# A change to a kernel

A Trainium2 kernel in Tile. Each change is traced through the code before it is run; then its result is given, and at the end why.

## The inputs

From the reference program:

~~~python
D_MODEL = 1024
BATCH = 1
SEQ = 256
DEPTH = 2
HEAD_DIM = 64
DIL_PAIRS = ((128, 1), (512, 4), (2048, 16))
N_DIL_GROUPS = len(DIL_PAIRS)
DIL_HEADS_PER_GROUP = 4
DIL_HEADS = N_DIL_GROUPS * DIL_HEADS_PER_GROUP
SB_HEADS = 4
DIL_WIDTH = DIL_HEADS * HEAD_DIM
SB_WIDTH = SB_HEADS * HEAD_DIM
DIL_OUT_WIDTH = DIL_HEADS_PER_GROUP * HEAD_DIM
N_BRANCHES = 2
IN_COLS = 3 * DIL_WIDTH + 3 * SB_WIDTH + N_BRANCHES * D_MODEL
D_FF = 2816
CONV_WIDTH = 3
ROPE_THETA = 500000.0
ROPE_DIM = HEAD_DIM // 4
Q_BLOCK = 128
NORM_EPS = 1e-5
MAX_POS_OFFSET = 4096
MASK_VALUE = -1e30
DEPTH_2 = 1
D_MIX = D_MODEL
GDN_WIDTH = D_MIX // 2
GDN_HEAD_DIM = 128
GDN_HEADS = GDN_WIDTH // GDN_HEAD_DIM
GDN_CHUNK = 64
LRU_WIDTH = D_MIX - GDN_WIDTH
LRU_BLOCKS = 8
LRU_BLOCK_DIM = LRU_WIDTH // LRU_BLOCKS
LRU_C = 8.0
CONV_WIDTH_2 = 4
D_FF_2 = 4 * D_MODEL
EPS = 1e-6
SPLIT_SIZES = (3 * GDN_WIDTH, GDN_WIDTH, GDN_HEADS, GDN_HEADS, LRU_WIDTH, LRU_WIDTH)
IN_COLS_2 = sum(SPLIT_SIZES)
def setup_inputs(seed=0):
    out = dict(first_inputs(seed))
    for name, value in second_inputs(seed + 1).items():
        if name != "x":
            out[name + "_2"] = value
    return out
def setup_inputs(seed=0):
    import zlib
    import numpy as np
    out = dict(_drawn_inputs(seed))
    spreads = {}
    factors = {'conv_b': 3.338,
     'norm_mix_w_2': 3.584,
     'gdn_norm_w_2': 18.183,
     'lru_conv_b_2': 10.263,
     'lru_gate_a_b_2': 200.0,
     'lru_gate_x_b_2': 64.0,
     'norm_mlp_w_2': 11.406,
     'final_norm_w_2': 21.888}
    for name, (base, spread) in spreads.items():
        noise = np.random.default_rng([zlib.crc32(name.encode()), seed]).standard_normal(out[name].shape)
        drawn = base * np.exp(spread * noise) if base else spread * noise
        out[name] = __import__('jax').numpy.asarray(drawn.astype(out[name].dtype))
    for name, factor in factors.items():
        out[name] = (out[name] * factor).astype(out[name].dtype)
    return out
~~~

## The kernel

This version passes the check below. Parts that the changes do not touch are left out, as marked.

~~~python
import math
from contextlib import ExitStack
import numpy as np
import concourse.bass as bass
import concourse.tile as tile
from concourse import mybir
F32 = mybir.dt.float32
F32R = mybir.dt.float32r
BF = mybir.dt.bfloat16
I32 = mybir.dt.int32
AF = mybir.ActivationFunctionType
OP = mybir.AluOpType
PSUM = bass.MemoryType.PSUM
P = 128
T = 256
KB = 8
L = 2
NFF = 22
NUP = 11
# ... lines 20 to 33 left out
VOFF, NV = _vec_layout()
# ... lines 35 to 39 left out
BUFS = {"a": 2, "ps": 4, "g": 4}
COFF = {"ident": 0, "ones": 128, "perm": 256, "gt": 384}
NCST = 512
def kernel_body(tc, I, O, tap=lambda *a: None, upto=99):
    nc = tc.nc
    V, S, PE, G = nc.vector, nc.scalar, nc.tensor, nc.gpsimd
    ctx = ExitStack()
    with ctx:
        cst = ctx.enter_context(tc.tile_pool(name="cst", bufs=1))
        rawp = ctx.enter_context(tc.tile_pool(name="raw", bufs=3))
        hip = ctx.enter_context(tc.tile_pool(name="hi", bufs=7))
        lop = ctx.enter_context(tc.tile_pool(name="lo", bufs=7))
# ... lines 52 to 68 stand in the diff
        gtm = cf[:, 384:512]
        def vc(name, j=0, n=1):
            o = VOFF[name][0] + j
            return vec[:, o:o + n]
# ... lines 73 to 81 stand in the diff
                lo = lop.tile([P, 1024], F32R, name="wl")
                S.activation(h, raw[:, j:j + 1024], AF.Copy)
# ... lines 84 to 104 stand in the diff
            for kb in range(KB):
                wh, wl = w(kb)
                for t in range(2):
                    c = slice(128 * t, 128 * t + 128)
                    o = ps[t]
                    PE.matmul(o, xh[:, kb, c], wh, start=kb == 0, stop=False, skip_group_check=True)
                    PE.matmul(o, xl[:, kb, c], wh, start=False, stop=False, skip_group_check=True)
                    PE.matmul(o, xh[:, kb, c], wl, start=False, stop=kb == KB - 1, skip_group_check=True)
            return ps
        class Norm:
            def __init__(self, tag="acc"):
                self.acc = nrm.tile([P, 2, T], F32, name="acc", tag=tag, bufs=1)
# ... lines 117 to 129 left out
        def rsqrt_cols(v, n):
            yi = nrm.tile([P, n], I32, name="yi", tag="yi", bufs=2)
            y = nrm.tile([P, n], F32, name="y", tag="y", bufs=4)
            t = nrm.tile([P, n], F32, name="t", tag="yt", bufs=2)
            V.tensor_scalar(yi, v.bitcast(I32), 1, None, op0=OP.arith_shift_right)
            V.tensor_scalar(yi, yi, -1.0, float(0x5f3759df), op0=OP.mult, op1=OP.add)
            cur = yi.bitcast(F32)
            for _ in range(3):
                V.scalar_tensor_tensor(t, cur, 1.0, cur, op0=OP.mult, op1=OP.mult)
                V.scalar_tensor_tensor(t, t, -0.5, v, op0=OP.mult, op1=OP.mult)
# ... lines 140 to 168 stand in the diff
        def split(h, lo, src):
            S.activation(h, src, AF.Copy)
            V.tensor_tensor(lo, src, h.bitcast(F32), op=OP.subtract)
# ... lines 172 to 188 stand in the diff
            V.tensor_scalar(a, a, vc("inv_freq"), None, op0=OP.mult)
            V.tensor_scalar(k, a, 1.0 / (2 * math.pi), 12582912.0, op0=OP.mult, op1=OP.add)
            V.tensor_scalar(k, k, -12582912.0, None, op0=OP.add)
# ... lines 192 to 194 left out
            for c in (c1, c2, c3):
# ... lines 196 to 206 stand in the diff
        x = [x]
        def gate_chunk(l, c, Gt, xh, xl, rb2):
            ps = mm_feat(chunk_w(I["w_in"][l, 6 + c]), xh, xl)
            for j in range(2):
                V.tensor_tensor(Gt[:, j], ps[j], rb2, op=OP.mult)
        def layer1(l, xh, xl, nm):
            with tc.tile_pool(name="gt", bufs=1) as gt:
# ... lines 214 to 216 left out
                yB = gt.tile([P, 2, T], F32R, name="yBh")
# ... lines 218 to 224 stand in the diff
                    skT = at.tile([P, 2, 2, T], F32, name="skT")
                    vt = at.tile([P, 2, 1024], F32, name="vt")
                    G.memset(kT[0:64, :, 1], 0.0)
                    G.memset(kT[64:128, :, 0], 0.0)
                    G.memset(skT[0:64, :, 1], 0.0)
# ... lines 230 to 243 stand in the diff
                            S.activation(q0, ps[j], AF.Copy)
                            pp = aps.tile([P, 2, T], F32, name="pp", tag="a", bufs=2)
                            PE.matmul(pp, perm, q0, start=True, stop=True)
# ... lines 247 to 250 left out
                            if mb < 6:
                                V.tensor_tensor(qT[:, mb:mb + 2], t1, t2, op=OP.add)
                            else:
# ... lines 254 to 275 stand in the diff
                                     bufs=2 if t == 0 else 1)
                        for h in range(4):
                            PE.matmul(z[:, h], sqT[:, h // 2, 128 * t:128 * t + 128],
# ... lines 279 to 308 stand in the diff
                        for h2 in range(2):
                            h = 2 * m + h2
                            r = slice(64 * h2, 64 * h2 + 64)
# ... lines 312 to 320 left out
                    for h in range(4):
                        p0 = at.tile([P, 3, T], F32, name="p0", tag="p0", bufs=2)
                        p1 = at.tile([P, 3, 128], F32, name="p1", tag="p1", bufs=2)
                        for t in range(2):
# ... lines 325 to 327 left out
                            for g in range(3):
                                hd = 4 * g + h
                                PE.matmul(s_[:, g], qT[:, hd // 2, 128 * t:128 * t + 128],
                                          kT[:, hd // 2, hd % 2, 0:n],
                                          start=True, stop=True,
                                          skip_group_check=True)
                            sm = at.tile([P, 3, n], F32, name="sm", tag="t4", bufs=4)
                            st = at.tile([P, 4], F32, name="st", tag="st", bufs=4)
# ... lines 336 to 342 stand in the diff
                            for s in range(t + 1):
                                pT = aps.tile([P, 3, 128], F32, name="pT", tag="a", bufs=2)
# ... lines 345 to 369 left out
                    tap(f"yB{l}", yB)
                with tc.tile_pool(name="mx", bufs=1, reuse_waits="tile") as mx, \
                        tc.tile_pool(name="mps", bufs=2, space=PSUM, reuse_waits="tile") as mps:
# ... lines 373 to 382 stand in the diff
                    ml = mx.tile([P, KB, T], F32R, name="ml")
                    for m in range(KB):
# ... lines 385 to 396 left out
                    for c in range(2):
                        w = chunk_w(I["w_out"][l, c])
                        ps = mm_feat(w, mh, ml)
                        residual(ps, 4 * c, nm, nxh, nxl, "norm_ffn", l * 8)
            tap(f"xm{l}", x[0])
# ... lines 402 to 411 stand in the diff
                        for kb in range(2):
# ... lines 413 to 421 stand in the diff
                    y = ff.tile([P, 2, T], F32, name="cy")
                    for j in range(2):
                        f = l * 66 + (2 * c + j) * 3
                        S.activation(y[:, j], au[:, j, 2:], AF.Identity, scale=vc("conv_w", f + 2),
                                     bias=vc("conv_b", l * 22 + 2 * c + j))
# ... lines 427 to 443 stand in the diff
                    for j in range(4):
                        residual_pair(acc[j], 2 * j, nm, xh, xl, "norm_mix", (l + 1) * 8)
# ... lines 446 to 457 left out
        def residual(ps, m, nm, nxh, nxl, gain, o):
            for j in range(2):
                residual_pair(ps[j], m + 2 * j, nm, nxh, nxl, gain, o)
# ... lines 461 to 468 left out
        V.tensor_tensor(g12, vc("norm_final", 0, 8), vc("norm_mix_w_2", 0, 8), op=OP.mult)
# ... lines 470 to 475 left out
        def conv4(src, name, i, bias, out):
            o = 4 * i
            S.activation(out, src[:, 3:], AF.Identity, scale=vc(name, o + 3), bias=bias)
            for k in range(3):
                V.scalar_tensor_tensor(out, src[:, k:k + T], vc(name, o + k), out, op0=OP.mult, op1=OP.add)
        def rsqrt_wide(pool, ps, scale, eps, tags=("rv", "ry", "rt")):
            v = pool.tile([P, 512], F32, name="rv", tag=tags[0])
# ... lines 483 to 490 stand in the diff
            return y
        with tc.tile_pool(name="pp", bufs=1) as pp, \
                tc.tile_pool(name="gps", bufs=4, space=PSUM, reuse_waits="tile") as gps:
            def bank(shape):
                return gps.tile(shape, F32, name="g", tag="g", bufs=4)
# ... lines 496 to 501 left out
            wbh = pp.tile([P, 64], F32R, name="wbh")
            wbl = pp.tile([P, 64], F32R, name="wbl")
            split(wbh, wbl, wba)
# ... lines 505 to 524 stand in the diff
            mh = pp.tile([P, KB, T], F32R, name="mh")
            ml = pp.tile([P, KB, T], F32R, name="ml")
            zs = pp.tile([P, 4, T], F32, name="zs")
            sc = pp.tile([P, 64], F32, name="sc")
            beta = sc[:, 0:8].rearrange("p (b h) -> p b h", b=2)
            gneg = sc[:, 8:16].rearrange("p (b h) -> p b h", b=2)
            sp8 = sc[:, 16:20]
# ... lines 532 to 546 stand in the diff
                        V.tensor_tensor(pad[:, :, 3:], ps[j], rb2, op=OP.mult)
# ... lines 548 to 556 stand in the diff
                s12 = sc[:, 24:36]
                V.tensor_tensor(s12[:, 0:8].rearrange("p (b h) -> p b h", b=2), pt[:, :, 4:8],
                                vc("dt_bias", 0, 4)[:, None, :].to_broadcast([P, 2, 4]), op=OP.add)
# ... lines 560 to 568 stand in the diff
                V.tensor_tensor(lw, lw, u, op=OP.subtract)
                V.scalar_tensor_tensor(lw, s12, 0.0, lw, op0=OP.max, op1=OP.add)
# ... lines 571 to 580 stand in the diff
                for i in range(4):
# ... lines 582 to 593 left out
                Em = g1.tile([P, 4, 384], F32, name="Em")
                for h in range(4):
                    d = bank([P, 384])
                    for b in range(2):
                        lg = g1.tile([P, P], F32, name="lg", tag="lg", bufs=4)
                        V.tensor_scalar(lg, gtm, gneg[:, b, h:h + 1], None, op0=OP.mult)
                        if b == 0:
                            PE.matmul(d[:, 0:256], lg, incl, start=True, stop=False, skip_group_check=True)
                            PE.matmul(d[:, 128:256], gneg[:, 1, h:h + 1].to_broadcast([P, P]),
                                      incl[:, 0:128], start=False, stop=True, skip_group_check=True)
# ... lines 604 to 610 stand in the diff
                tap("Em", Em)
# ... lines 612 to 627 left out
            with tc.tile_pool(name="g2", bufs=1, reuse_waits="tile") as g2:
# ... lines 629 to 641 left out
                for n in range(1, 7):
                    for b in range(2):
                        dg = NP_[:, :, 256 * b:256 * b + 128]
                        py = bank([P, 4, P])
                        for h in range(4):
                            PE.matmul(py[:, h], dg[:, h], W[b][:, h], start=True, stop=True,
                                      skip_group_check=True)
                        Y = g2.tile([P, 4, P], F32, name="Y", tag="Y" + "ab"[b])
# ... lines 650 to 664 stand in the diff
                for b in range(2):
                    pu = bank([P, 4, P])
# ... lines 667 to 670 left out
                    if b == 0:
# ... lines 672 to 678 left out
                        V.tensor_tensor(R, VV[:, 1], px, op=OP.subtract)
                    V.tensor_tensor(ut, pu, beta[:, b, :, None].to_broadcast([P, 4, P]), op=OP.mult)
# ... lines 681 to 686 stand in the diff
                    V.memset(pad[:, :, 0:3], 0.0)
                    V.tensor_tensor(pad[:, :, 3:], ps[j], rb2, op=OP.mult)
# ... lines 689 to 693 left out
                for j, bn in enumerate(("lru_gate_a_b_2", "lru_gate_x_b_2")):
                    g_ = g2.tile([P, 4, T], F32, name=f"lg{j}")
                    for i in range(2):
                        pg = bank([P, 2, T])
                        for k in range(2):
# ... lines 699 to 705 stand in the diff
                gel = g2.tile([P, 4, T], F32, name="gel")
                for j in range(2):
                    V.tensor_tensor(gel[:, 2 * j:2 * j + 2], ps[j], rb2, op=OP.mult)
                ps = mm_feat(chunk_w(I["w_in_2"][5]), xh, xl)
# ... lines 710 to 730 stand in the diff
                        h = 2 * j + i
                        PE.matmul(po[:, i], U[0][:, h], AT[:, h, 0:256], start=True, stop=False,
# ... lines 733 to 740 left out
                    PE.matmul(ps, ones, sq, start=True, stop=True)
                    y = rsqrt_wide(g2, ps, 1.0 / 128, 1e-6, ("Ya", "ry", "Yb"))
# ... lines 743 to 773 stand in the diff
                    t_ = ff.tile([P, 2, T], F32, name="t_")
# ... lines 775 to 790 stand in the diff
                nc.sync.dma_start(O["out"][:, m], y)
# ... lines 792 to 828 left out
    vec = np.zeros((P, NV), f)
# ... lines 830 to 856 left out
    cf = np.zeros((P, NCST), f)
# ... lines 858 to 893 left out
    I = {k: nc.dram_tensor(f"in_{k}", v.shape, mybir.dt.from_np(v.dtype), kind="ExternalInput").ap()
         for k, v in arrays.items()}
# ... lines 896 to 901 left out
~~~

## The check

Each version is built for the chip and then run in the instruction-level simulator with its race detector on. The run must end, and the outputs must be finite and agree with the reference within bounds. A version can fail by a data race, a semaphore race, a deadlock, NaN or inf, wrong values, a read of memory that it has not written, or a refusal by the build. The simulator fills memory that was never written with NaN and refuses most reads of bytes that still belong to an earlier tile. Tile gives a tile its slot at its first write; tiles of one tag take their slots in the order in which the code first writes them, while other ready work may be reordered; a deadlock over slots is found when the kernel is built.

## Change 1, to the kernel above

~~~diff
--- before.py
+++ after.py
@@ -52,17 +52,16 @@
         xp = ctx.enter_context(tc.tile_pool(name="xp", bufs=1))
         nrm = ctx.enter_context(tc.tile_pool(name="nrm", bufs=1))
         mm = ctx.enter_context(tc.tile_pool(name="mm", bufs=4, space=PSUM))
+        D = nc.sync
         vec = cst.tile([P, NV], F32, name="vec")
-        S.dma_start(vec, I["vec"])
         x = xp.tile([P, KB, T], F32, name="x")
-        for j in range(2):
-            S.dma_start(x[:, 4 * j:4 * j + 4], I["xT"][:, 4 * j:4 * j + 4])
         cf = cst.tile([P, NCST], F32, name="cf")
-        S.dma_start(cf, I["cf"])
         b1 = ctx.enter_context(ExitStack())
         cst1 = b1.enter_context(tc.tile_pool(name="cst1", bufs=1))
         msk = cst1.tile([P, NM], BF, name="msk")
-        S.dma_start(msk, I["msk"])
+        pos_i = cst1.tile([P, T], I32, name="pos_i")
+        S.dma_start(vec[:, 0:8], I["vec"][:, 0:8])
+        D.dma_start(x[:, 0:2], I["xT"][:, 0:2])
         ident = cf[:, 0:128]
         ones = cf[:, 128:256]
         perm = cf[:, 256:384]
@@ -73,9 +72,28 @@
         def mk(name):
             o, w = MOFF[name]
             return msk[:, o:o + w]
-        def unit(ap):
+        NOSYNC = mybir.DependencyInfo(mybir.DependencyClass.NoSync, mybir.DependencyReason.DATA)
+        cur = {"load": None, "ops": []}
+        def act_set(name):
+            p = S.preload_act_table_set(name)
+            for i in cur["ops"]:
+                tc.add_manual_dep(p.ins, i.ins.name, NOSYNC, reason="tables")
+            cur["load"], cur["ops"] = p, []
+        def act(*a, **k):
+            i = S.activation(*a, **k)
+            tc.add_manual_dep(i.ins, cur["load"].ins.name, NOSYNC, reason="tables")
+            cur["ops"].append(i)
+            return i
+        act_set("silu_and_others")
+        def load(ap, pieces=1, between=()):
             raw = rawp.tile([P, 2048], F32, name="raw")
-            nc.sync.dma_start(raw, ap)
+            n = 2048 // pieces
+            for j in range(pieces):
+                D.dma_start(raw[:, n * j:n * j + n], ap[:, n * j:n * j + n])
+                if between:
+                    between.pop(0)()
+            return raw
+        def convert(raw):
             out = []
             for j in range(0, 2048, 1024):
                 h = hip.tile([P, 1024], F32R, name="wh")
@@ -84,21 +102,31 @@
                 V.tensor_tensor(lo, raw[:, j:j + 1024], h.bitcast(F32), op=OP.subtract)
                 out.append((h, lo))
             return out
+        def unit(ap):
+            return convert(load(ap))
+        def cols512(us):
+            return lambda kb: tuple(u[:, 512 * (kb % 2):512 * (kb % 2) + 512] for u in us[kb // 2])
         def chunk_w(ap):
-            us = unit(ap[:, 0:2048]) + unit(ap[:, 2048:4096])
-            return lambda kb: tuple(u[:, 512 * (kb % 2):512 * (kb % 2) + 512] for u in us[kb // 2])
+            return cols512(unit(ap[:, 0:2048]) + unit(ap[:, 2048:4096]))
         def three(out, wh, wl, xh, xl, start, stop):
             PE.matmul(out, wh, xh, start=start, stop=False, skip_group_check=True)
             PE.matmul(out, wh, xl, start=False, stop=False, skip_group_check=True)
             PE.matmul(out, wl, xh, start=False, stop=stop, skip_group_check=True)
-        def mm_feat(w, xh, xl):
-            ps = [mm.tile([P, 2, T], F32, name="ps", tag="ps", bufs=4) for _ in range(2)]
-            for kb in range(KB):
+        def banks2():
+            return [mm.tile([P, 2, T], F32, name="ps", tag="ps", bufs=4) for _ in range(2)]
+        def mm_part(ps, w, xh, xl, kbs, first_kb, last_kb):
+            for kb in kbs:
                 wh, wl = w(kb)
                 for m in range(4):
                     c = slice(128 * m, 128 * m + 128)
                     three(ps[m // 2][:, m % 2], wh[:, c], wl[:, c], xh[:, kb], xl[:, kb],
-                          kb == 0 and m % 2 == 0, kb == KB - 1)
+                          kb == first_kb and m % 2 == 0, kb == last_kb)
+        def mm_feat(w, xh, xl, mid=None):
+            ps = banks2()
+            mm_part(ps, w, xh, xl, range(0, 4), 0, 7)
+            if mid is not None:
+                mid()
+            mm_part(ps, w, xh, xl, range(4, 8), 0, 7)
             return ps
         def mm_tok(w, xh, xl):
             ps = [mm.tile([P, 512], F32, name="ps", tag="ps", bufs=4) for _ in range(2)]
@@ -140,29 +168,27 @@
                 V.scalar_tensor_tensor(y, t, 1.5, cur, op0=OP.add, op1=OP.mult)
                 cur = y
             return y
-        def bcast_cols(cols, pool, tag):
-            b = pool.tile([P, 512], F32, name="bc", tag=tag, bufs=BUFS[tag])
+        def mean_cols(nm, eps, bank):
+            a = nm.acc[:, 0]
+            V.tensor_tensor(a, a, nm.acc[:, 1], op=OP.add)
+            ps = bank()
             for h in range(2):
-                PE.matmul(b[:, 128 * h:128 * h + 128], cols[:, h:h + 1].to_broadcast([P, P]), ident,
-                          start=h == 0, stop=True, skip_group_check=True)
-            return b[:, 0:T]
-        def mean_cols(acc, eps, pool, tag):
-            ps = pool.tile([P, 512], F32, name="mc", tag=tag, bufs=BUFS[tag])
-            for h in range(2):
-                for j in range(2):
-                    PE.matmul(ps[:, 128 * h:128 * h + 128], acc[:, j, 128 * h:128 * h + 128], ones,
-                              start=h == 0 and j == 0, stop=j == 1, skip_group_check=True)
+                PE.matmul(ps[:, 128 * h:128 * h + 128], a[:, 128 * h:128 * h + 128], ones,
+                          start=True, stop=True, skip_group_check=True)
             v = nrm.tile([P, 2], F32, name="v", tag="v", bufs=2)
             V.tensor_scalar(v, ps.rearrange("p (h c) -> p h c", h=4)[:, 0:2, 0], 1.0 / 1024, eps,
                             op0=OP.mult, op1=OP.add)
             return v
-        def rstd(acc, eps, pool, tag):
-            v = mean_cols(acc, eps, pool, tag)
-            col = rsqrt_cols(v, 2)
-            b = bcast_cols(col, pool, tag)
+        def rstd_cols(nm, eps, bank):
+            return rsqrt_cols(mean_cols(nm, eps, bank), 2)
+        def rows(cols, bank):
+            b = bank()
+            for h in range(2):
+                PE.matmul(b[:, 128 * h:128 * h + 128], cols[:, h:h + 1].to_broadcast([P, P]), ident,
+                          start=True, stop=True, skip_group_check=True)
             rb = nrm.tile([P, T], F32, name="rb", tag="rb", bufs=2)
-            V.tensor_copy(rb, b)
-            return col, rb
+            V.tensor_copy(rb, b[:, 0:T])
+            return rb
         def split_scaled(h, lo, src, gain):
             S.activation(h, src, AF.Copy, scale=gain)
             V.scalar_tensor_tensor(lo, src, gain, h.bitcast(F32), op0=OP.mult, op1=OP.subtract)
@@ -172,17 +198,33 @@
         def new_x():
             return (xp.tile([P, KB, T], F32R, name="xh", tag="xh"),
                     xp.tile([P, KB, T], F32R, name="xl", tag="xl"))
+        wz = cst.tile([P, 512], BF, name="wz")
+        V.memset(wz, 0.0)
+        wps = mm.tile([P, 512], F32, name="wps", tag="ps", bufs=4)
+        for _ in range(9):
+            PE.matmul(wps, wz[:, 0:128], wz, start=True, stop=True)
+        def rest():
+            D.dma_start(cf, I["cf"])
+            D.dma_start(vec[:, 8:], I["vec"][:, 8:])
+            D.dma_start(pos_i, I["pos"].to_broadcast([P, T]))
+            D.dma_start(msk, I["msk"])
+        first = [lambda j=j: D.dma_start(x[:, 2 * j:2 * j + 2], I["xT"][:, 2 * j:2 * j + 2])
+                 for j in range(1, 4)] + [rest]
+        raws = [load(I["w_in"][0, 3, :, 2048 * j:2048 * j + 2048], 2, first) for j in range(2)]
         xh, xl = new_x()
         nm = Norm()
+        w_first = []
         for j in range(4):
             for m in (2 * j, 2 * j + 1):
                 split_scaled(xh[:, m], xl[:, m], x[:, m], vc("norm_mix", m))
+            if j % 2 == 0:
+                w_first += convert(raws[j // 2])
+        w_first = cols512(w_first)
+        for j in range(4):
             nm.add(x[:, 2 * j:2 * j + 2])
         cosT = cst1.tile([P, T], F32, name="cosT")
         sinT = cst1.tile([P, T], F32, name="sinT")
         with tc.tile_pool(name="rt", bufs=1) as rt:
-            pos_i = rt.tile([P, T], I32, name="pos_i")
-            S.dma_start(pos_i, I["pos"].to_broadcast([P, T]))
             a = rt.tile([P, T], F32, name="a")
             k = rt.tile([P, T], F32, name="k")
             V.tensor_copy(a, pos_i)
@@ -196,11 +238,11 @@
                 V.scalar_tensor_tensor(a, k, -c, a, op0=OP.mult, op1=OP.add)
             lim = 3.1415925
             V.tensor_scalar(a, a, lim, -lim, op0=OP.min, op1=OP.max)
-            S.activation(sinT, a, AF.Sin)
+            act(sinT, a, AF.Sin)
             V.tensor_scalar(k, a, -1.0, None, op0=OP.mult)
             V.tensor_tensor(k, k, a, op=OP.max)
             V.tensor_scalar(k, k, -1.0, math.pi / 2, op0=OP.mult, op1=OP.add)
-            S.activation(cosT, k, AF.Sin)
+            act(cosT, k, AF.Sin)
             V.tensor_scalar(sinT, sinT, vc("sgn"), None, op0=OP.mult)
             V.tensor_scalar(cosT, cosT, -1.0, None, op0=OP.add)
             V.tensor_scalar(cosT, cosT, vc("rope"), 1.0, op0=OP.mult, op1=OP.add)
@@ -218,7 +260,7 @@
                 yBl = gt.tile([P, 2, T], F32R, name="yBl")
                 with tc.tile_pool(name="at", bufs=1, reuse_waits="tile") as at, \
                         tc.tile_pool(name="aps", bufs=1, space=PSUM, reuse_waits="tile") as aps:
-                    col, rb = rstd(nm.acc, 1e-5, aps, "a")
+                    ab = lambda: aps.tile([P, 512], F32, name="ab", tag="a", bufs=2)
                     qT = at.tile([P, 6, T], F32, name="qT")
                     kT = at.tile([P, 6, 2, T], F32, name="kT")
                     sqT = at.tile([P, 2, T], F32, name="sqT")
@@ -230,14 +272,9 @@
                     G.memset(skT[64:128, :, 0], 0.0)
                     cosR = at.tile([P, T], F32, name="cosR")
                     sinR = at.tile([P, T], F32, name="sinR")
-                    V.tensor_tensor(cosR, cosT, rb, op=OP.mult)
-                    V.tensor_tensor(sinR, sinT, rb, op=OP.mult)
                     cb = cosR[:, None, :].to_broadcast([P, 2, T])
                     sb = sinR[:, None, :].to_broadcast([P, 2, T])
-                    rb2 = rb[:, None, :].to_broadcast([P, 2, T])
-                    for c in range(3):
-                        w = chunk_w(I["w_in"][l, c])
-                        ps = mm_feat(w, xh, xl)
+                    def rope(c, ps):
                         for j in range(2):
                             mb = 4 * c + 2 * j
                             q0 = at.tile([P, 2, T], F32, name="q0", tag="t4", bufs=4)
@@ -254,22 +291,24 @@
                                 for h in range(2):
                                     r = slice(64 * h, 64 * h + 64)
                                     V.tensor_tensor(kT[r, mb - 6:mb - 4, h], t1[r], t2[r], op=OP.add)
-                    w = chunk_w(I["w_in"][l, 3])
-                    ps = mm_feat(w, xh, xl)
-                    V.scalar_tensor_tensor(sqT, ps[0], 0.125, rb2, op0=OP.mult, op1=OP.mult)
-                    for h in range(2):
-                        r = slice(64 * h, 64 * h + 64)
-                        V.tensor_tensor(skT[r, :, h], ps[1][r], rb2[r], op=OP.mult)
-                    for c in range(2):
-                        w = chunk_w(I["w_in"][l, 4 + c])
-                        ps = mm_tok(w, xh, xl)
+                    def vals(c, ps):
                         for t in range(2):
                             S.activation(vt[:, t, 512 * c:512 * c + 512], ps[t], AF.Copy,
                                          scale=col[:, t:t + 1])
-                    tap(f"qT{l}", qT)
-                    tap(f"kT{l}", kT)
-                    tap(f"vt{l}", vt)
-                    pt = {}
+                    ps3 = mm_feat(w_first if l == 0 else chunk_w(I["w_in"][l, 3]), xh, xl)
+                    col = rstd_cols(nm, 1e-5, ab)
+                    box = []
+                    ps0 = mm_feat(chunk_w(I["w_in"][l, 0]), xh, xl, lambda: box.append(rows(col, ab)))
+                    rb = box[0]
+                    rb2 = rb[:, None, :].to_broadcast([P, 2, T])
+                    V.scalar_tensor_tensor(sqT, ps3[0], 0.125, rb2, op0=OP.mult, op1=OP.mult)
+                    for h in range(2):
+                        r = slice(64 * h, 64 * h + 64)
+                        V.tensor_tensor(skT[r, :, h], ps3[1][r], rb2[r], op=OP.mult)
+                    V.tensor_tensor(cosR, cosT, rb, op=OP.mult)
+                    V.tensor_tensor(sinR, sinT, rb, op=OP.mult)
+                    act_set("natural_log_exp_and_others")
+                    zs = []
                     for t in range(2):
                         n = 128 * (t + 1)
                         z = aps.tile([P, 4, n], F32, name="z", tag="a" if t == 0 else "b",
@@ -279,30 +318,42 @@
                                       skT[:, h // 2, h % 2, 0:n], start=True,
                                       stop=True, skip_group_check=True)
                         neg = mk(f"sn{t}")[:, None, :].to_broadcast([P, 4, n])
-                        zm = at.tile([P, 4, n], F32, name="zm", tag="t4", bufs=4)
+                        zm = at.tile([P, 4, n], F32, name=f"zm{t}")
                         V.tensor_tensor(zm, z, neg, op=OP.add)
                         e = at.tile([P, 4, n], F32, name="e", tag="t4", bufs=4)
                         S.activation(e, zm, AF.Abs)
-                        S.activation(e, e, AF.Exp, scale=-1.0)
-                        S.activation(e, e, AF.Ln, bias=1.0)
+                        act(e, e, AF.Exp, scale=-1.0)
+                        act(e, e, AF.Ln, bias=1.0)
                         V.scalar_tensor_tensor(e, zm, 0.0, e, op0=OP.max, op1=OP.add)
                         cs = at.tile([P, 4, n], F32, name="cs", tag="t4", bufs=4)
                         for h in range(4):
                             er = e[:, h, ::-1]
                             V.tensor_tensor_scan(cs[:, h, ::-1], er, er, 0.0, op0=OP.add, op1=OP.max)
                         V.tensor_tensor(zm, zm, cs, op=OP.subtract)
-                        S.activation(zm, zm, AF.Exp)
-                        tap(f"sb{l}{t}", zm)
+                        act(zm, zm, AF.Exp)
+                        zs.append(zm)
+                    ps1 = mm_feat(chunk_w(I["w_in"][l, 1]), xh, xl)
+                    rope(0, ps0)
+                    ps2 = mm_feat(chunk_w(I["w_in"][l, 2]), xh, xl)
+                    rope(1, ps1)
+                    ps4 = mm_tok(chunk_w(I["w_in"][l, 4]), xh, xl)
+                    rope(2, ps2)
+                    ps5 = mm_tok(chunk_w(I["w_in"][l, 5]), xh, xl)
+                    vals(0, ps4)
+                    vals(1, ps5)
+                    tap(f"qT{l}", qT)
+                    tap(f"kT{l}", kT)
+                    tap(f"vt{l}", vt)
+                    pt = [at.tile([P, 4, T], F32, name="st0", tag="p0", bufs=2),
+                          at.tile([P, 4, 128], F32, name="st1", tag="p1", bufs=2)]
+                    for t in range(2):
                         for s in range(t + 1):
                             pT = aps.tile([P, 4, 128], F32, name="pT", tag="a", bufs=2)
                             for h in range(4):
-                                PE.transpose(pT[:, h], zm[:, h, 128 * s:128 * s + 128], ident)
-                            if t == 0:
-                                pt[0] = at.tile([P, 4, T], F32, name="st0", tag="p0", bufs=2)
+                                PE.transpose(pT[:, h], zs[t][:, h, 128 * s:128 * s + 128], ident)
                             if s == 0:
                                 S.activation(pt[0][:, :, 128 * t:128 * t + 128], pT, AF.Copy)
                             else:
-                                pt[1] = at.tile([P, 4, 128], F32, name="st1", tag="p1", bufs=2)
                                 S.activation(pt[1], pT, AF.Copy)
                     for m in range(2):
                         o = aps.tile([P, T], F32, name="o", tag="a", bufs=2)
@@ -336,7 +387,7 @@
                             V.tensor_tensor_reduce(sm, s_, mk(f"d{t}").rearrange("p (g s) -> p g s", g=3),
                                                    1.0, -3e38, OP.add, OP.max, st[:, 0:1])
                             V.tensor_scalar(st[:, 1:2], st[:, 0:1], -0.125, None, op0=OP.mult)
-                            S.activation(sm, sm, AF.Exp, bias=st[:, 1:2], scale=0.125,
+                            act(sm, sm, AF.Exp, bias=st[:, 1:2], scale=0.125,
                                          accum_out=st[:, 2:3])
                             V.reciprocal(st[:, 3:4], st[:, 2:3])
                             V.tensor_scalar(sm, sm, st[:, 3:4], None, op0=OP.mult)
@@ -373,10 +424,11 @@
                     for c in range(2, 4):
                         Gt.append(mx.tile([P, 2, 2, T], F32, name=f"G{c}"))
                         gate_chunk(l, c, Gt[c], xh, xl, rb2)
+                    act_set("sigmoid_and_others")
                     for m in range(KB):
                         for b in range(2):
                             g = Gt[m // 2][:, m % 2, b]
-                            S.activation(g, g, AF.Sigmoid, bias=vc("b_gate", l * 16 + 8 * b + m))
+                            act(g, g, AF.Sigmoid, bias=vc("b_gate", l * 16 + 8 * b + m))
                     wa = unit(I["w_proj"][l, :, 0:2048])
                     wb = unit(I["w_proj"][l, :, 2048:4096])
                     mh = mx.tile([P, KB, T], F32R, name="mh")
@@ -402,10 +454,8 @@
             xh, xl = nxh, nxl
             with tc.tile_pool(name="ff", bufs=2) as ff, \
                     tc.tile_pool(name="fps", bufs=1, space=PSUM, reuse_waits="tile") as fps:
-                col, rb = rstd(nm.acc, 1e-5, mm, "ps")
-                rb2 = rb[:, None, :].to_broadcast([P, 2, T])
-                acc = [fps.tile([P, 2, T], F32, name=f"acc{j}") for j in range(4)]
-                pend = None
+                act_set("silu_and_others")
+                accb = lambda: fps.tile([P, 512], F32, name="nb", tag="acc3")
                 def down(c, gh, gl, wd):
                     last = c == NUP - 1
                     for m in range(KB):
@@ -413,9 +463,18 @@
                             cc = slice(128 * m, 128 * m + 128)
                             three(acc[m // 2][:, m % 2], wd[kb][0][:, cc], wd[kb][1][:, cc], gh[:, kb], gl[:, kb],
                                   c == 0 and kb == 0 and m % 2 == 0, last and kb == 1)
+                box = []
+                ps_next = mm_feat(chunk_w(I["w_up"][l, 0]), xh, xl)
+                col = rstd_cols(nm, 1e-5, accb)
                 for c in range(NUP):
-                    w = chunk_w(I["w_up"][l, c])
-                    ps = mm_feat(w, xh, xl)
+                    ps = ps_next
+                    if c + 1 < NUP:
+                        ps_next = mm_feat(chunk_w(I["w_up"][l, c + 1]), xh, xl,
+                                          (lambda: box.append(rows(col, accb))) if c == 0 else None)
+                    if c == 0:
+                        rb = box[0]
+                        rb2 = rb[:, None, :].to_broadcast([P, 2, T])
+                        acc = [fps.tile([P, 2, T], F32, name=f"acc{j}", tag=f"acc{j}") for j in range(4)]
                     au = ff.tile([P, 2, T + 2], F32, name="au")
                     V.memset(au[:, :, 0:2], 0.0)
                     V.tensor_tensor(au[:, :, 2:], ps[0], rb2, op=OP.mult)
@@ -427,17 +486,14 @@
                         for k in range(2):
                             V.scalar_tensor_tensor(y[:, j], au[:, j, k:k + T], vc("conv_w", f + k), y[:, j],
                                                    op0=OP.mult, op1=OP.add)
-                    S.activation(y, y, AF.Silu)
+                    act(y, y, AF.Silu)
                     b = ff.tile([P, 2, T], F32, name="bu")
                     V.tensor_tensor(b, ps[1], rb2, op=OP.mult)
                     V.tensor_tensor(b, b, y, op=OP.mult)
                     gh = ff.tile([P, 2, T], F32R, name="gh")
                     gl = ff.tile([P, 2, T], F32R, name="gl")
                     split(gh, gl, b)
-                    if pend is not None:
-                        down(*pend)
-                    pend = (c, gh, gl, unit(I["w_down"][l, c]))
-                down(*pend)
+                    down(c, gh, gl, unit(I["w_down"][l, c]))
                 nm = Norm()
                 xh, xl = new_x()
                 if l + 1 < L:
@@ -483,8 +539,8 @@
             y = pool.tile([P, 512], F32, name="ry", tag=tags[1])
             t = pool.tile([P, 512], F32, name="rt", tag=tags[2])
             V.tensor_scalar(v, ps, scale, eps, op0=OP.mult, op1=OP.add)
-            S.activation(y, v, AF.Ln)
-            S.activation(y, y, AF.Exp, scale=-0.5)
+            act(y, v, AF.Ln)
+            act(y, y, AF.Exp, scale=-0.5)
             S.activation(t, y, AF.Square)
             V.scalar_tensor_tensor(t, t, -0.5, v, op0=OP.mult, op1=OP.mult)
             V.scalar_tensor_tensor(y, t, 1.5, y, op0=OP.add, op1=OP.mult)
@@ -505,20 +561,7 @@
             incl = pp.tile([P, T], F32, name="incl")
             V.tensor_copy(incl, m2[:, 0:256])
             lvl = [m2[:, 256 + 128 * n:384 + 128 * n][:, None, :].to_broadcast([P, 4, P]) for n in range(7)]
-            v1 = mean_cols(nm[0].acc, 1e-5, gps, "g")
-            r1 = rsqrt_cols(v1, 2)
-            v2 = mean_cols(nm[1].acc, 0.0, gps, "g")
-            V.tensor_tensor(v2, v2, r1, op=OP.mult)
-            V.tensor_tensor(v2, v2, r1, op=OP.mult)
-            V.tensor_scalar(v2, v2, 1e-6, None, op0=OP.add)
-            r2 = rsqrt_cols(v2, 2)
-            r12 = nrm.tile([P, 2], F32, name="r12")
-            V.tensor_tensor(r12, r1, r2, op=OP.mult)
-            rb = nrm.tile([P, T], F32, name="rb", tag="rb", bufs=2)
-            V.tensor_copy(rb, bcast_cols(r12, gps, "g"))
-            rb2 = rb[:, None, :].to_broadcast([P, 2, T])
-            r1b = nrm.tile([P, T], F32, name="rb", tag="rb", bufs=2)
-            V.tensor_copy(r1b, bcast_cols(r1, gps, "g"))
+            gb = lambda: bank([P, 512])
             NP_ = pp.tile([P, 4, 384], F32, name="NP")
             AT = pp.tile([P, 4, 384], F32, name="AT")
             VV = pp.tile([P, 2, 4, P], F32, name="VV")
@@ -532,15 +575,31 @@
             sp4 = sc[:, 20:24]
             with tc.tile_pool(name="g1", bufs=1, reuse_waits="tile") as g1:
                 qk = []
+                ps_next = mm_feat(chunk_w(I["w_in_2"][0]), xh, xl)
+                pb = bank([8, T])
+                for kb in range(KB):
+                    three(pb, wbh[:, 8 * kb:8 * kb + 8], wbl[:, 8 * kb:8 * kb + 8], xh[:, kb],
+                          xl[:, kb], kb == 0, kb == KB - 1)
+                v2 = mean_cols(nm[1], 0.0, gb)
+                r1 = rsqrt_cols(mean_cols(nm[0], 1e-5, gb), 2)
+                V.tensor_tensor(v2, v2, r1, op=OP.mult)
+                V.tensor_tensor(v2, v2, r1, op=OP.mult)
+                V.tensor_scalar(v2, v2, 1e-6, None, op0=OP.add)
+                r2 = rsqrt_cols(v2, 2)
+                r12 = nrm.tile([P, 2], F32, name="r12")
+                V.tensor_tensor(r12, r1, r2, op=OP.mult)
+                box = []
                 for c in range(3):
-                    ps = mm_feat(chunk_w(I["w_in_2"][c]), xh, xl)
-                    if c == 1:
-                        pb = bank([8, T])
-                        for kb in range(KB):
-                            three(pb, wbh[:, 8 * kb:8 * kb + 8], wbl[:, 8 * kb:8 * kb + 8], xh[:, kb],
-                                  xl[:, kb], kb == 0, kb == KB - 1)
+                    ps = ps_next
+                    if c < 2:
+                        ps_next = mm_feat(chunk_w(I["w_in_2"][c + 1]), xh, xl,
+                                          (lambda: box.append(rows(r12, gb))) if c == 0 else None)
+                    if c == 0:
+                        rb = box[0]
+                        rb2 = rb[:, None, :].to_broadcast([P, 2, T])
                         ba = g1.tile([8, T], F32, name="ba")
                         V.tensor_tensor(ba, pb, rb[0:8], op=OP.mult)
+                        r1b = rows(r1, gb)
                     for j in range(2):
                         pad = g1.tile([P, 2, T + 3], F32, name="pad", tag="pad", bufs=2)
                         V.memset(pad[:, :, 0:3], 0.0)
@@ -548,9 +607,10 @@
                         q = g1.tile([P, 2, T], F32, name=f"q{c}{j}")
                         for i in range(2):
                             conv4(pad[:, i], "gdn_conv_w_2", 4 * c + 2 * j + i, 0.0, q[:, i])
-                        S.activation(q, q, AF.Silu)
+                        act(q, q, AF.Silu)
                         qk.append(q)
                 tap("qkv", qk[0])
+                act_set("natural_log_exp_and_others")
                 pt = bank([P, 2, 8])
                 for b in range(2):
                     PE.transpose(pt[:, b], ba[:, 128 * b:128 * b + 128], ident[0:8, 0:8])
@@ -560,9 +620,9 @@
                 V.tensor_scalar(s12[:, 8:12], vc("lru_a_param_2", 0, 4), -1.0, None, op0=OP.mult)
                 u, w1, lw = sc[:, 36:48], sc[:, 48:60], g1.tile([P, 12], F32, name="lw")
                 S.activation(u, s12, AF.Abs)
-                S.activation(u, u, AF.Exp, scale=-1.0)
+                act(u, u, AF.Exp, scale=-1.0)
                 V.tensor_scalar(w1, u, 1.0, None, op0=OP.add)
-                S.activation(lw, w1, AF.Ln)
+                act(lw, w1, AF.Ln)
                 V.scalar_tensor_tensor(u, w1, 1.0, u, op0=OP.subtract, op1=OP.subtract)
                 V.reciprocal(w1, w1)
                 V.tensor_tensor(u, u, w1, op=OP.mult)
@@ -571,10 +631,10 @@
                 V.tensor_scalar(sp8, lw[:, 8:12], -8.0, None, op0=OP.mult)
                 V.tensor_scalar(sp4, lw[:, 8:12], 4.0, None, op0=OP.mult)
                 ea = sc[:, 60:64]
-                S.activation(ea, vc("A_log", 0, 4), AF.Exp)
+                act(ea, vc("A_log", 0, 4), AF.Exp)
                 V.scalar_tensor_tensor(gneg, lw[:, 0:8].rearrange("p (b h) -> p b h", b=2), -1.0,
                                        ea[:, None, :].to_broadcast([P, 2, 4]), op0=OP.mult, op1=OP.mult)
-                S.activation(beta, pt[:, :, 0:4], AF.Exp, scale=-1.0)
+                act(beta, pt[:, :, 0:4], AF.Exp, scale=-1.0)
                 V.tensor_scalar(beta, beta, 1.0, None, op0=OP.add)
                 V.reciprocal(beta, beta)
                 tap("sc", sc)
@@ -604,7 +664,7 @@
                         else:
                             PE.matmul(d[:, 256:384], lg, incl[:, 0:128], start=True, stop=True,
                                       skip_group_check=True)
-                    S.activation(Em[:, h], d, AF.Exp)
+                    act(Em[:, h], d, AF.Exp)
                 for b in range(2):
                     e = Em[:, :, 256 * b:256 * b + 128]
                     V.tensor_tensor(e, e, m2[:, 0:128][:, None, :].to_broadcast([P, 4, P]), op=OP.mult)
@@ -650,15 +710,19 @@
                         V.tensor_tensor(Y, py, lvl[n], op=OP.mult)
                         pz = bank([P, 4, P])
                         if n < 6:
-                            pw = bank([P, 4, P])
                             for h in range(4):
-                                PE.matmul(pw[:, h], Tr[b][:, h], Y[:, h], start=True, stop=True,
+                                PE.matmul(pz[:, h], Tr[b][:, h], Y[:, h], start=True, stop=True,
                                           skip_group_check=True)
-                            V.tensor_tensor(W[b], W[b], pw, op=OP.subtract)
-                        for h in range(4):
-                            PE.matmul(pz[:, h], Y[:, h], Tr[b][:, h], start=True, stop=True,
-                                      skip_group_check=True)
-                        V.tensor_tensor(Tr[b], Tr[b], pz, op=OP.subtract)
+                            V.tensor_tensor(W[b], W[b], pz, op=OP.subtract)
+                            pz = bank([P, 4, P])
+                            for h in range(4):
+                                PE.transpose(pz[:, h], W[b][:, h], ident)
+                            S.activation(Tr[b], pz, AF.Copy)
+                        else:
+                            for h in range(4):
+                                PE.matmul(pz[:, h], Y[:, h], Tr[b][:, h], start=True, stop=True,
+                                          skip_group_check=True)
+                            V.tensor_tensor(Tr[b], Tr[b], pz, op=OP.subtract)
                 tap("T0", Tr[0])
                 U = []
                 R = VV[:, 0]
@@ -681,6 +745,7 @@
                     U.append(ut)
                 tap("U0", U[0])
                 ps = mm_feat(chunk_w(I["w_in_2"][3]), xh, xl)
+                act_set("sigmoid_and_others")
                 xr = g2.tile([P, 4, T], F32, name="xr")
                 for j in range(2):
                     pad = g2.tile([P, 2, T + 3], F32, name="lpad", tag="lpad", bufs=1)
@@ -699,7 +764,7 @@
                             PE.matmul(pg[:, k], bd[:, j, 2 * i + k], xr[:, 2 * i + k], start=True, stop=True,
                                       skip_group_check=True)
                         for k in range(2):
-                            S.activation(g_[:, 2 * i + k], pg[:, k], AF.Sigmoid, bias=vc(bn, 2 * i + k))
+                            act(g_[:, 2 * i + k], pg[:, k], AF.Sigmoid, bias=vc(bn, 2 * i + k))
                     gate.append(g_)
                 r_, i_ = gate
                 ps = mm_feat(chunk_w(I["w_in_2"][4]), xh, xl)
@@ -710,21 +775,33 @@
                 for j in range(2):
                     V.tensor_tensor(zs[:, 2 * j:2 * j + 2], ps[j], rb2, op=OP.mult)
                 a_ = g2.tile([P, 4, T], F32, name="la")
+                act_set("exp_and_others")
                 for m in range(4):
-                    S.activation(a_[:, m], r_[:, m], AF.Exp, scale=sp8[:, m:m + 1])
-                    S.activation(r_[:, m], r_[:, m], AF.Tanh, scale=sp4[:, m:m + 1])
+                    act(a_[:, m], r_[:, m], AF.Exp, scale=sp8[:, m:m + 1])
+                    act(r_[:, m], r_[:, m], AF.Tanh, scale=sp4[:, m:m + 1])
                 V.tensor_tensor(i_, i_, xr, op=OP.mult)
-                S.activation(r_, r_, AF.Sqrt)
+                act_set("sqrt_and_others")
+                act(r_, r_, AF.Sqrt)
                 V.scalar_tensor_tensor(r_, a_, 1.0, r_, op0=OP.add, op1=OP.mult)
                 V.tensor_tensor(r_, r_, i_, op=OP.mult)
                 for m in range(4):
                     V.tensor_tensor_scan(xr[:, m], a_[:, m], r_[:, m], 0.0, op0=OP.mult, op1=OP.add)
                 tap("lh", xr)
-                S.activation(gel, gel, AF.Gelu_apprx_tanh)
+                act_set("gelu_apprx_tanh_and_others")
+                act(gel, gel, AF.Gelu_apprx_tanh)
                 V.tensor_tensor(gel, gel, xr, op=OP.mult)
                 split(mh[:, 4:8], ml[:, 4:8], gel)
-                S.activation(zs, zs, AF.Silu)
+                act_set("silu_and_others")
+                act(zs, zs, AF.Silu)
                 V.tensor_scalar(zs, zs, vc("gdn_norm_w_2"), None, op0=OP.mult)
+                act_set("natural_log_exp_and_others")
+                for m in range(KB):
+                    V.scalar_tensor_tensor(x[0][:, m], x[0][:, m], vc("norm_final", m), r1b,
+                                           op0=OP.mult, op1=OP.mult)
+                wo = [[unit(I["w_out_2"][c, :, 2048 * k:2048 * k + 2048]) for c in range(2)] for k in (1, 0)]
+                pso = [banks2(), banks2()]
+                for c in range(2):
+                    mm_part(pso[c], cols512([None, None] + wo[0][c]), mh, ml, range(4, 8), 4, 3)
                 for j in range(2):
                     po = bank([P, 2, T])
                     for i in range(2):
@@ -743,31 +820,35 @@
                     V.tensor_tensor(o_, o_, y.rearrange("p (h t) -> p h t", h=2), op=OP.mult)
                     V.tensor_tensor(o_, o_, zs[:, 2 * j:2 * j + 2], op=OP.mult)
                     split(mh[:, 2 * j:2 * j + 2], ml[:, 2 * j:2 * j + 2], o_)
-                for m in range(KB):
-                    V.scalar_tensor_tensor(x[0][:, m], x[0][:, m], vc("norm_final", m), r1b,
-                                           op0=OP.mult, op1=OP.mult)
                 tap("mh", mh)
                 nm = Norm()
                 nxh, nxl = new_x()
                 for c in range(2):
-                    ps = mm_feat(chunk_w(I["w_out_2"][c]), mh, ml)
-                    residual(ps, 4 * c, nm, nxh, nxl, "norm_mlp_w_2", 0)
+                    mm_part(pso[c], cols512(wo[1][c]), mh, ml, range(0, 4), 4, 3)
+                    residual(pso[c], 4 * c, nm, nxh, nxl, "norm_mlp_w_2", 0)
         tap("x2", x[0])
         xh, xl = nxh, nxl
         with tc.tile_pool(name="f2", bufs=2) as ff, \
                 tc.tile_pool(name="f2ps", bufs=1, space=PSUM, reuse_waits="tile") as fps:
-            col, rb = rstd(nm.acc, 1e-6, mm, "ps")
-            rb2 = rb[:, None, :].to_broadcast([P, 2, T])
-            acc = [fps.tile([P, 2, T], F32, name=f"acc{j}") for j in range(4)]
-            pend = None
+            accb = lambda: fps.tile([P, 512], F32, name="nb", tag="acc3")
             def down2(c, gh, gl, wd):
                 for m in range(KB):
                     cc = slice(128 * m, 128 * m + 128)
                     for kb in range(4):
                         three(acc[m // 2][:, m % 2], wd[kb][0][:, cc], wd[kb][1][:, cc], gh[:, kb], gl[:, kb],
                               c == 0 and kb == 0 and m % 2 == 0, c == 7 and kb == 3)
+            box = []
+            ps_next = mm_feat(chunk_w(I["w_ff1"][0]), xh, xl)
+            col = rstd_cols(nm, 1e-6, accb)
             for c in range(8):
-                ps = mm_feat(chunk_w(I["w_ff1"][c]), xh, xl)
+                ps = ps_next
+                if c < 7:
+                    ps_next = mm_feat(chunk_w(I["w_ff1"][c + 1]), xh, xl,
+                                      (lambda: box.append(rows(col, accb))) if c == 0 else None)
+                if c == 0:
+                    rb = box[0]
+                    rb2 = rb[:, None, :].to_broadcast([P, 2, T])
+                    acc = [fps.tile([P, 2, T], F32, name=f"acc{j}", tag=f"acc{j}") for j in range(4)]
                 gh = ff.tile([P, 4, T], F32R, name="gh")
                 gl = ff.tile([P, 4, T], F32R, name="gl")
                 for j in range(2):
@@ -775,16 +856,14 @@
                     V.tensor_tensor(t_, ps[j], rb2, op=OP.mult)
                     V.scalar_tensor_tensor(t_, t_, 0.0, t_, op0=OP.max, op1=OP.mult)
                     split(gh[:, 2 * j:2 * j + 2], gl[:, 2 * j:2 * j + 2], t_)
-                if pend is not None:
-                    down2(*pend)
-                pend = (c, gh, gl, unit(I["w_ff2"][c, :, 0:2048]) + unit(I["w_ff2"][c, :, 2048:4096]))
-            down2(*pend)
+                down2(c, gh, gl, unit(I["w_ff2"][c, :, 0:2048]) + unit(I["w_ff2"][c, :, 2048:4096]))
             nm = Norm()
             for j in range(4):
                 xx = x[0][:, 2 * j:2 * j + 2]
                 V.tensor_tensor(xx, acc[j], xx, op=OP.add)
                 nm.add(xx)
-            col, rb = rstd(nm.acc, 1e-6, mm, "ps")
+            mb = lambda: mm.tile([P, 512], F32, name="ps", tag="ps", bufs=4)
+            rb = rows(rstd_cols(nm, 1e-6, mb), mb)
             for m in range(KB):
                 y = ff.tile([P, T], F32, name="yo", bufs=4)
                 V.scalar_tensor_tensor(y, x[0][:, m], vc("final_norm_w_2", m), rb, op0=OP.mult, op1=OP.mult)
~~~

### Trace

1. Hunks in order.
- Opening: loads move to `nc.sync`. `vec` and `x` arrive in pieces, and `pos_i` moves to `cst1`.
- Helpers: `act_set`/`act` add NoSync edges; `load`/`convert` split `unit`.
- `mm_part`, `banks2` and `mm_feat(mid)` are new; `rstd_cols`/`rows` replace `rstd`/`bcast_cols`.
- Warm-up: `wz`, with `wps` in tag "ps", then the first chunk preloaded as `w_first`.
- layer1 attention: chunk order 3, 0, then z, 1, 2, 4, 5. New `zm0`/`zm1`; `st0`/`st1` are created earlier.
- FFN: `ps_next` runs one chunk ahead, `nb` shares tag "acc3", and `pend` is gone.
- Second block: `pb` and the norms sit before the c loop, the `Tr` update becomes a transpose of `W`, and `wo` is preloaded with `pso` started at kb 4.
- f2: same pattern as the FFN, with the tail on `mb`.

2. Opening loads. Is every byte written before its first read? `vec[:, 0:8]` and `vec[:, 8:]` cover `vec`. `x[:, 0:2]` plus j=1..3 covers 0..7. `first` holds 3+1 entries and `load(..., 2, first)` is called twice, so there are 4 pieces and 4 pops, and `rest` runs on the last. The lambdas run before `x = [x]`, so the name still means the tile. The first read, `split_scaled`, is traced after all of them. `wps` needs only `wz`, which is memset; it is never read, so its zeros harm nothing.

3. Weight tiles. `w_first` takes 4 of the 7 "wh" slots. `cols512` maps kb 0..7 to kb//2 = 0..3, columns 512*(kb%2), the old mapping. The next chunk's converts follow `ps3`'s matmuls, which release them.

4. `mean_cols`. The two halves of acc are added in place; is acc read again? Each `Norm` goes to `mean_cols` once. The two matmuls both have start=True in one bank. The skill's PSUM page says first_mm clears bits of the bank and not data, and neither group accumulates further, so columns 0..127 survive the second start. The read takes columns 0 and 128, both written. `rows` has the same shape and reads `b[:, 0:T]` only.

5. `mm_feat` with `mid`. `rows` lands between kb 3 and kb 4 of an open group, but its bank belongs to another pool ("a", "g" or "acc3"), so the open group's bits stay. `ps` start falls on kb 0, m 0 and 2: the odd m finds cleared bits and overwrites.

6. layer1 "ps" slots (4). ps3 takes 2 and ps0 takes 2. sqT and skT read ps3 and need rb, made inside ps0, so nothing there waits for a fifth bank. ps1 takes ps3's pair; `rope(0, ps0)` comes before ps2; `rope(1, ps1)` before ps4; `rope(2, ps2)` before ps5. Traced order alone is feasible. `col` and `rb` are set before `vals` and `gate_chunk` run.

7. aps. `ab` is [P,512], one bank, as z for t=0 and pp are. The mean bank and the rows bank are finished before z. z for t=1 is 4 KiB, tag "b", as before. Tag t4 per t carries e and cs, two live; rope uses three. `zs[0]` and `zs[1]` have their own tags, so neither holds a "t4" slot until the transposes. Writes to pt: (t,s)=(0,0) writes pt[0] columns 0..127, (1,0) writes 128..255, (1,1) writes pt[1]. All are filled.

8. SBUF growth in this phase: zm0 2 KiB, zm1 4 KiB, wz 1 KiB, pos_i 1 KiB. Printed parts: raw 24, hi and lo 56, xp 24, `at` about 68 with zm. With cst, masks, nrm and gt this comes near 207 KiB against about 208. Some tiles of gt, nrm and at are in left-out lines, so the total cannot be formed. This remains a residual risk.

9. FFN banks. mm 4 plus acc0..acc3 = 8. Tag "acc3" has one slot: the mean bank is read by `V.tensor_scalar`, then rows by `V.tensor_copy`, then `acc[3]` is first written in `down(0)`. Could `down(0)` precede the rows matmul? First writes within a tag keep code order. c=0: ps chunk 0, ps_next chunk 1. c=1: chunk 2 takes chunk 0's banks, whose readers (`au`, `b`) were traced at c=0. c=10: no next. `acc` exists before `down` is called. f2 gives the same count with c=7 last.

10. Second block. "g" has 4 slots: pb, v2's bank, v1's bank, rows(r12), then rows(r1) takes a freed one. Tag "y" has 4 slots with 3 tiles per call: r1 is the third, and the second call needs three more. The fourth slot plus the two dead ones suffice, so r1 survives to `rows(r1, gb)`. Tag "v" has 2: v2 and v1. Tag "rb" has 2: rb and r1b. `ba` reads pb after `rb = box[0]`.

11. `Tr` update. Old: W -= Tr^T·Y and Tr -= Y^T·Tr. If W = Tr^T, the new Tr is the transpose of the new W, so `PE.transpose(pz[:, h], W[b][:, h], ident)` gives the same matrix. The initial pair is in left-out lines, but the old two updates keep exactly that relation. n=6 keeps the old matmul, and W is not needed afterwards. `pz` is rebound to a fresh bank after its read; the unused first handle at n<6 does not exist twice.

12. `wo`: 4 units × 2 = 8 "wh" tiles against 7 slots, all traced before their matmuls. Deadlock? Tile 8 needs a slot. Tiles 1 and 2 are wo[0][0], read by `mm_part(pso[0], ..., range(4, 8), 4, 3)`. That needs mh[:, 4:8], split earlier from gel, and pso banks whose former readers are traced earlier. Nothing in it depends on tile 8, so the matmuls are ready work and free tile 1. The old f2 loop also had 4 pending plus 4 chunk tiles traced before their readers, so the scheduler resolves this shape. Raw with 3 slots drains through converts.

13. `pso` indices: kb 4..7 → kb//2 = 2,3 → `[None, None] + wo[0][c]`; kb 0..3 → wo[1][c][0..1]. Start is at kb 4 and stop at kb 3. The four banks stay held; po and the ones matmul use "g". mh[:, 0:4] is written before the second half. Moving the x[0] scaling earlier crosses no printed reader of x[0] before `residual`.

14. Tables. Edges all point back in trace order: `p` after old ops, `act` after the load. Exp/Ln/Silu/Sigmoid/Tanh/Sqrt/Gelu each follow a fitting set name. Sin stands under "silu_and_others"; the Trainium skill does not list that set. It does say that a compiler pass puts a load before every activation that needs one. Abs, Copy and Square are unordered fillers; the skill's ScalarE page names copy and abs among those in every set.

15. Weighing. No certain fault was found. The riskiest new access is the eighth "wh" tile of `wo`, closed by `mm_part(pso[c], cols512([None, None] + wo[0][c]), ...)`, which can run first. Remaining doubts are SBUF space in layer1 and the table-set name. The forecast is that it passes.

Verdict before the run: it passes the check (chance of passing: 80 in 100).

### Result

The version passed the check.

## Why change 1 passed

A near version read memory that it had not written, or went out of bounds:

~~~text
RuntimeError: Attempt to read data for sbuf tensor x_77 (id: 7) accessed memory that's uninitialized
~~~

From that version to this one:

~~~diff
--- before.py
+++ after.py
@@ -86,11 +86,13 @@
             return i
         act_set("silu_and_others")
-        def unit(ap, pieces=1):
+        def load(ap, pieces=1, between=()):
             raw = rawp.tile([P, 2048], F32, name="raw")
             n = 2048 // pieces
-            for j in range(0, 2048, n):
-                D.dma_start(raw[:, j:j + n], ap[:, j:j + n])
-                if pieces > 1:
-                    first.pop(0)()
+            for j in range(pieces):
+                D.dma_start(raw[:, n * j:n * j + n], ap[:, n * j:n * j + n])
+                if between:
+                    between.pop(0)()
+            return raw
+        def convert(raw):
             out = []
             for j in range(0, 2048, 1024):
@@ -101,8 +103,10 @@
                 out.append((h, lo))
             return out
+        def unit(ap):
+            return convert(load(ap))
         def cols512(us):
             return lambda kb: tuple(u[:, 512 * (kb % 2):512 * (kb % 2) + 512] for u in us[kb // 2])
-        def chunk_w(ap, pieces=1):
-            return cols512(unit(ap[:, 0:2048], pieces) + unit(ap[:, 2048:4096], pieces))
+        def chunk_w(ap):
+            return cols512(unit(ap[:, 0:2048]) + unit(ap[:, 2048:4096]))
         def three(out, wh, wl, xh, xl, start, stop):
             PE.matmul(out, wh, xh, start=start, stop=False, skip_group_check=True)
@@ -200,10 +204,4 @@
         for _ in range(9):
             PE.matmul(wps, wz[:, 0:128], wz, start=True, stop=True)
-        xh, xl = new_x()
-        for m in range(KB):
-            split_scaled(xh[:, m], xl[:, m], x[:, m], vc("norm_mix", m))
-        nm = Norm()
-        first = [lambda j=j: D.dma_start(x[:, 2 * j:2 * j + 2], I["xT"][:, 2 * j:2 * j + 2])
-                 for j in range(1, 4)]
         def rest():
             D.dma_start(cf, I["cf"])
@@ -211,6 +209,16 @@
             D.dma_start(pos_i, I["pos"].to_broadcast([P, T]))
             D.dma_start(msk, I["msk"])
-        first.append(rest)
-        w_first = chunk_w(I["w_in"][0, 3], 2)
+        first = [lambda j=j: D.dma_start(x[:, 2 * j:2 * j + 2], I["xT"][:, 2 * j:2 * j + 2])
+                 for j in range(1, 4)] + [rest]
+        raws = [load(I["w_in"][0, 3, :, 2048 * j:2048 * j + 2048], 2, first) for j in range(2)]
+        xh, xl = new_x()
+        nm = Norm()
+        w_first = []
+        for j in range(4):
+            for m in (2 * j, 2 * j + 1):
+                split_scaled(xh[:, m], xl[:, m], x[:, m], vc("norm_mix", m))
+            if j % 2 == 0:
+                w_first += convert(raws[j // 2])
+        w_first = cols512(w_first)
         for j in range(4):
             nm.add(x[:, 2 * j:2 * j + 2])
~~~

The place most easily broken is the piecewise load of `x`. The opening code issues only `D.dma_start(x[:, 0:2], I["xT"][:, 0:2])`. The other six blocks come from the lambdas in `first`, which write nothing until `between.pop(0)()` calls them.

Here `raws = [load(I["w_in"][0, 3, :, 2048 * j:2048 * j + 2048], 2, first) for j in range(2)]` stands before the loop with `split_scaled(xh[:, m], xl[:, m], x[:, m], vc("norm_mix", m))`. Two loads of two pieces make four pops: blocks 2 and 3, then 4 and 5, then 6 and 7, then `rest`. All of `x`, and `vec[:, 8:]`, therefore have a writer in code order before the splits, and Tile can order each read after it.

The near version traced all eight `split_scaled` calls before `chunk_w(I["w_in"][0, 3], 2)` popped the first lambda. From m = 2 on, the read had no earlier writer. Its message, an uninitialized read of `x_77`, fits this. The message names only the tensor, so m = 2 is the likely first read.

The deciding rule comes from the code and the message: a tile's bytes need a write earlier in the traced order, since Tile derives its waits from the accesses recorded so far.

On a chip. No chip run of this version is shown, and a pass in the simulator leaves that open.

The trace in hindsight. The forecast was right. Step 2 decided it: "The first read, `split_scaled`, is traced after all of them", with four pops counted correctly. Step 15 ranked the eighth "wh" tile as riskiest, while the near run failed on `x`.

Step 1 is too broad: "loads move to `nc.sync`". The first piece of `vec` stays on the scalar queue, in `S.dma_start(vec[:, 0:8], I["vec"][:, 0:8])`; nothing in the forecast rests on this.

Step 10 is false: "3 tiles per call: r1 is the third". `rsqrt_cols` makes `y` once, before `for _ in range(3)`, so there is one "y" tile per call; r1 survives all the same.

Step 11 is false: "the unused first handle at n<6". The first `pz` holds the product subtracted from `W[b]`.

The pass settles step 8's space doubt, step 12's slots and that the build accepts the table edges. Steps 7 (rope's three tiles), 8 and 11 (the initial `W`, `Tr` pair) leaned on left-out lines.

To carry over. When one load is cut into pieces issued through deferred callbacks, find the call that runs each callback, count the pops, and check that every piece is issued in code order before its first reader.
